# A change to a kernel

A Trainium2 kernel in Tile for eight cores. Each change is traced through the code before it is run; then its result is given, and at the end why.

## The inputs

From the reference program:

~~~python
D_MODEL = 1024
BATCH = 1
SEQ = 256
DEPTH = 2
N_HEADS = 16
HEAD_DIM = D_MODEL // N_HEADS
N_KV_GROUPS = 4
HEADS_PER_GROUP = N_HEADS // N_KV_GROUPS
N_BRANCH = 3
CMP_LEN = 32
CMP_STRIDE = 16
CMP_HIDDEN = 4 * HEAD_DIM
SLC_LEN = 64
SLC_TOP_N = 16
WINDOW = 512
Q_BLOCK = 64
D_FF = 2816
CONV_WIDTH = 3
RMS_EPS = 1e-6
NEG_INF = -1e30
FORCE_SCORE = 1e30
kernel_name = "yoco_shortconv_nsa_macaron_trunk"
_drawn_inputs = setup_float32
def setup_float32(seed: int = 0) -> dict:
    key = jax.random.key(0)
    ks = jax.random.split(key, 20)
    f32 = jnp.float32
    D = D_MODEL
    n_a = DEPTH // 2
    n_b = DEPTH - n_a
    kv_cols = N_BRANCH * 2 * N_KV_GROUPS * HEAD_DIM
    def dense(k, shape, fan_in):
        return jax.random.normal(k, shape, f32) * fan_in ** -0.5
    def small(k, shape, s):
        return jax.random.normal(k, shape, f32) * s
    return {
        "x": jax.random.normal(ks[0], (BATCH, SEQ, D), f32),
        "c": jax.random.normal(ks[1], (BATCH, D), f32),
        "ada_w": dense(ks[2], (DEPTH, D, 9 * D), D),
        "ada_b": small(ks[3], (DEPTH, 9 * D), 0.01),
        "norm_g": 1.0 + small(ks[4], (DEPTH, 3, 2, D), 0.05),
        "ffn_w_in": dense(ks[5], (DEPTH, 2, D, 2 * D_FF), D),
        "ffn_w_out": dense(ks[6], (DEPTH, 2, D_FF, D), D_FF),
        "a_w_in": dense(ks[7], (n_a, D, 3 * D), D),
        "a_conv": dense(ks[8], (n_a, CONV_WIDTH, D), CONV_WIDTH),
        "a_w_out": dense(ks[9], (n_a, D, D), D),
        "kv_norm_g": 1.0 + small(ks[10], (D,), 0.05),
        "kv_ada_w": dense(ks[11], (D, 2 * D), D),
        "kv_ada_b": small(ks[12], (2 * D,), 0.01),
        "kv_w": dense(ks[13], (D, kv_cols), D),
        "cmp_pos": small(ks[14], (2, CMP_LEN, HEAD_DIM), 0.1),
        "cmp_w1": dense(ks[15], (2, CMP_LEN * HEAD_DIM, CMP_HIDDEN), CMP_LEN * HEAD_DIM),
        "cmp_w2": dense(ks[16], (2, CMP_HIDDEN, HEAD_DIM), CMP_HIDDEN),
        "b_w_in": dense(ks[17], (n_b, D, N_HEADS * HEAD_DIM + N_BRANCH * N_HEADS), D),
        "b_w_out": dense(ks[18], (n_b, N_HEADS * HEAD_DIM, D), N_HEADS * HEAD_DIM),
    }
def setup_float32(seed=0):
    import zlib
    import numpy as np
    out = dict(_drawn_inputs(seed))
    spreads = {}
    factors = {'ada_b': 2.838, 'kv_norm_g': 3.079, 'kv_ada_b': 8.0, 'cmp_pos': 9.158}
    for name, (base, spread) in spreads.items():
        noise = np.random.default_rng([zlib.crc32(name.encode()), seed]).standard_normal(out[name].shape)
        drawn = base * np.exp(spread * noise) if base else spread * noise
        out[name] = jnp.asarray(drawn.astype(out[name].dtype))
    for name, factor in factors.items():
        out[name] = (out[name] * factor).astype(out[name].dtype)
    return out
def setup_inputs():
    return {k: jnp.asarray(v).astype(jnp.bfloat16) for k, v in setup_float32(0).items()}
~~~

## The kernel

This version passes the check below.

~~~python
import math
import concourse.bass as bass
from concourse import mybir
BF = mybir.dt.bfloat16
F32 = mybir.dt.float32
ALU = mybir.AluOpType
ACT = mybir.ActivationFunctionType
AX = mybir.AxisListType
GROUPS = [list(range(8))]
W8 = ("core_a", "core_b", "hbm")
D = 1024
NEG = -1e30
EPS = 1e-6
def input_shard_spec():
    return {
        "ffn_w_out": (None, None, W8, None),
        "a_w_out": (None, W8, None),
        "b_w_out": (None, W8, None),
        "a_conv": (None, None, W8),
        "kv_ada_w": (None, W8),
        "cmp_w1": ("hbm", None, None),
        "cmp_w2": ("hbm", None, None),
        "cmp_pos": ("hbm", None, None),
    }
class K:
    def __init__(self, tc, ins, outs):
        self.tc, self.nc = tc, tc.nc
        full = lambda v: v[tuple(slice(None) for _ in v.shape)]
        self.ins = {k: full(v) for k, v in ins.items()}
        self.out = full(outs[0])
    def t(self, shape, dt, name, pool=None):
        return (pool or self.cp).tile(shape, dt, name=name)
    def ps(self, tag, shape, dt=F32):
        return self.pp[tag].tile(shape, dt, name="ps_" + tag)
    def load(self, out, in_):
        return self.nc.sync.dma_start(out=out, in_=in_)
    def exchange(self, dst, src, pace=0, **pat):
        cc = self.cc
        sem = self.sems.pop(0)
        inc = cc.remote_dma_broadcast_einops(dst, src, remote_sem=sem, **pat)
        if pace and self.queue:
            self.pump(pace, self.nc.gpsimd.nop())
        cc.wait_inc(sem, inc, acquire=[dst])
    def buffers(self):
        self.yr = [[self.t([128, 1024], BF, f"y_rcv{a}{i}") for i in range(2)] for a in range(2)]
        self.hr = [[self.t([128, 8, 8, 16], BF, f"h_rcv{a}{i}") for i in range(2)] for a in range(2)]
        self.kr = [self.t([128, 8, 8, 16], BF, f"k_rcv{a}") for a in range(2)]
        self.mr = {(l, s): self.t([128, 8, 3], F32, f"m_rcv{l}{s}") for l in range(2) for s in range(3)}
        self.mkr = self.t([128, 8, 2], F32, "mk_rcv")
        self.cr = self.t([128, 8, 16], BF, "c_rcv")
        every = self.yr[0] + self.yr[1] + self.hr[0] + self.hr[1] + self.kr + list(self.mr.values()) + [self.mkr, self.cr]
        full = lambda v: v[tuple(slice(None) for _ in v.shape)]
        return [full(v) for v in every]
    def sigmoid(self, out, z, scale=1.0):
        nc = self.nc
        nc.vector.tensor_scalar_max(out, z, -40.0 / scale)
        nc.scalar.activation(out, out, ACT.Exp, scale=-scale)
        nc.scalar.activation(out, out, ACT.Ln, bias=1.0)
        return nc.scalar.activation(out, out, ACT.Exp, scale=-1.0)
    def rsqrt(self, y, ss):
        self.nc.scalar.activation(y, ss, ACT.Ln, scale=1.0 / D, bias=self.eps[:])
        self.nc.scalar.activation(y, y, ACT.Exp, scale=-0.5)
    def load_vecs(self):
        nc, ins = self.nc, self.ins
        v1 = self.t([128, 128], BF, "v1")
        v2 = self.t([128, 128], BF, "v2")
        v3 = self.t([128, 128], BF, "v3")
        rows = lambda ap, n: ap.rearrange(n + " (c q) -> (" + n + " c) q", q=128)
        self.load(v1[0:8, :], rows(ins["c"], "b"))
        self.load(v1[8:104, :], ins["norm_g"].rearrange("l s j (c q) -> (l s j c) q", q=128))
        self.load(v2[0:72, :], rows(ins["ada_b"][0:1], "b"))
        self.v = (v1, v2, v3)
    def load_late_vecs(self):
        ins, v3 = self.ins, self.v[2]
        rows = lambda ap, n: ap.rearrange(n + " (c q) -> (" + n + " c) q", q=128)
        self.q(0.1, v3[0:72, :], rows(ins["ada_b"][1:2], "b"))
        self.q(0.1, v3[72:80, :], ins["kv_norm_g"].rearrange("(c q) -> c q", q=128))
        self.q(0.1, v3[80:96, :], ins["kv_ada_b"].rearrange("(c q) -> c q", q=128))
        self.q(0.1, v3[96:99, :], ins["a_conv"][0])
        self.q(0.1, v3[99:115, :], ins["cmp_pos"].rearrange("k (j l) d -> (k j) (l d)", l=2))
    def consts(self):
        nc = self.nc
        ident = self.t([128, 128], BF, "ident")
        nc.gpsimd.memset(ident[:], 0.0)
        nc.gpsimd.affine_select(out=ident[:], in_=ident[:], compare_op=ALU.not_equal, fill=1.0, base=0, pattern=[[-1, 128]], channel_multiplier=1)
        self.ident = ident
        self.eps = self.t([128, 1], F32, "eps")
        nc.vector.memset(self.eps[:], EPS)
        self.ones = self.t([128, 128], BF, "ones")
        nc.vector.memset(self.ones[:], 1.0)
        selr = self.t([128, 16], F32, "selr")
        nc.vector.reduce_sum(selr[:], ident[:].rearrange("p (r j) -> p j r", j=16), axis=AX.X)
        self.identf = self.t([6, 6], F32, "identf")
        nc.vector.tensor_copy(self.identf[:], ident[0:6, 0:6])
        self.sel = self.t([128, 16], BF, "sel")
        nc.vector.tensor_copy(self.sel[:], selr[:])
    def late_consts(self):
        nc = self.nc
        mask = self.t([128, 128], BF, "mask")
        nc.gpsimd.memset(mask[:], 0.0)
        nc.gpsimd.affine_select(out=mask[:], in_=mask[:], compare_op=ALU.is_ge, fill=NEG, base=0, pattern=[[-1, 128]], channel_multiplier=1)
        self.mask = mask
        self.cmask = []
        for a in range(2):
            m = self.t([128, 16], BF, f"cmask{a}")
            nc.gpsimd.memset(m[:], 0.0)
            nc.gpsimd.affine_select(out=m[:], in_=m[:], compare_op=ALU.is_ge, fill=NEG, base=a * 128 - 31, pattern=[[-16, 16]], channel_multiplier=1)
            self.cmask.append(m)
        yield
        self.valid = self.t([128, 1], F32, "valid")
        nc.gpsimd.memset(self.valid[:], 1.0)
        nc.gpsimd.affine_select(out=self.valid[:], in_=self.valid[:], compare_op=ALU.is_ge, fill=0.0, base=-31, pattern=[[0, 1]], channel_multiplier=1)
        it = self.t([128, 544], F32, "iota")
        nc.gpsimd.iota(it[:, 0:256], pattern=[[1, 256]], base=0, channel_multiplier=0, allow_small_or_imprecise_dtypes=True)
        nc.gpsimd.iota(it[:, 256:512], pattern=[[1, 256]], base=0, channel_multiplier=0, allow_small_or_imprecise_dtypes=True)
        nc.gpsimd.iota(it[:, 512:528], pattern=[[16, 16]], base=31, channel_multiplier=0, allow_small_or_imprecise_dtypes=True)
        nc.gpsimd.iota(it[:, 528:544], pattern=[[1, 16]], base=1, channel_multiplier=0, allow_small_or_imprecise_dtypes=True)
        yield
        slope = self.t([128, 16], F32, "slope")
        nc.scalar.activation(slope[:], it[:, 528:544], ACT.Exp, scale=-0.5 * math.log(2.0))
        own = self.t([128, 2], F32, "slope_own")
        nc.vector.tensor_copy(own[:], slope[:, bass.ds(self.pid_v * 2, 2)])
        hi = self.t([128, 2], BF, "slope_hi")
        nc.vector.tensor_copy(hi[:], own[:])
        lo = self.t([128, 2], BF, "slope_lo")
        nc.vector.tensor_tensor(lo[:], own[:], hi[:], ALU.subtract)
        self.qa, self.ka = [], []
        for j in range(2):
            q = self.t([128, 256], BF, f"qa{j}")
            k = self.t([128, 528], BF, f"ka{j}")
            nc.gpsimd.memset(q[:], 0.0)
            nc.gpsimd.memset(k[:], 0.0)
            r = 64 if j == 0 else 0
            for off, s in ((0, hi), (32, lo)):
                nc.vector.tensor_copy(q[r + off:r + off + 1, :], s[r + off:r + off + 1, j:j + 1].to_broadcast([1, 256]))
                nc.vector.tensor_copy(k[r + off:r + off + 1, :], it[r + off:r + off + 1, 0:528])
            self.qa.append(q)
            self.ka.append(k)
            yield
    def q(self, us, out, in_):
        self.queue.append((us, out, in_))
    def pump(self, us, after=None):
        while self.queue and us > 0:
            t, out, in_ = self.queue.pop(0)
            i = self.load(out, in_)
            if after is not None:
                self.tc.add_manual_dep(i.ins, after.ins.name, mybir.DependencyInfo(mybir.DependencyClass.Sync, mybir.DependencyReason.DATA), reason="load pacing")
            us -= t
    def load_ada(self, layer, sub):
        w = self.ap_.tile([128, 8, 384], BF, name="ada_w")
        src = self.ins["ada_w"][layer].rearrange("(k p) f -> p k f", p=128)
        for k in range(0, 8, 4):
            self.q(1.2, w[:, k:k + 4], src[:, k:k + 4, bass.ds(self.pid_s * 384 + sub * 3072, 384)])
        self.ada_w[layer, sub] = w
    def load_ffn(self, layer, i):
        nc, ins = self.nc, self.ins
        w = self.t([128, 8, 2, 352], BF, f"win{layer}{i}")
        src = ins["ffn_w_in"][layer, i].rearrange("(k p) f -> p k f", p=128)
        for g in range(2):
            for k in range(0, 8, 4):
                self.q(1.1, w[:, k:k + 4, g, :], src[:, k:k + 4, bass.ds(self.pid_s * 352 + g * 2816, 352)])
        wo = self.t([128, 3, D], BF, f"wout{layer}{i}")
        self.q(0.8, wo[:, 0, :], ins["ffn_w_out"][layer, i, 0:128])
        self.q(0.8, wo[:, 1, :], ins["ffn_w_out"][layer, i, 128:256])
        self.q(0.7, wo[0:96, 2, :], ins["ffn_w_out"][layer, i, 256:352])
        return w, wo
    def load_conv(self):
        ins = self.ins
        w = self.t([128, 8, 3, 128], BF, "wconv")
        src = ins["a_w_in"][0].rearrange("(k p) f -> p k f", p=128)
        for j in (1, 2, 0):
            for k in range(0, 8, 4):
                self.q(0.75, w[:, k:k + 4, j, :], src[:, k:k + 4, bass.ds(self.pid_s * 128 + j * 1024, 128)])
        wo = self.t([128, 1, D], BF, "wconvo")
        self.q(0.8, wo[:, 0, :], ins["a_w_out"][0])
        return w, wo
    def load_kv(self):
        ins = self.ins
        wa = self.t([128, 8, 256], BF, "kvada")
        for k in range(0, 8, 4):
            self.q(0.8, wa[:, k:k + 4], ins["kv_ada_w"].rearrange("(k p) f -> p k f", p=128)[:, k:k + 4])
        src = ins["kv_w"].rearrange("(k p) f -> p k f", p=128)
        g = (self.pid_s // 2) * 64
        wk = self.t([128, 8, 2, 64], BF, "wk")
        wv = self.t([128, 8, 2, 64], BF, "wv")
        wc = self.t([128, 8, 64], BF, "wc")
        self.kvq = []
        self.kvq.append((0.8, wc[:], src[:, :, bass.ds(g + (self.pid_s % 2) * 256, 64)]))
        for b in range(2):
            self.kvq.append((0.8, wk[:, :, b, :], src[:, :, bass.ds(g + (b + 1) * 512, 64)]))
            self.kvq.append((0.8, wv[:, :, b, :], src[:, :, bass.ds(g + (b + 1) * 512 + 256, 64)]))
        w1 = self.t([128, 16, 256], BF, "cmpw1")
        for j in range(0, 16, 4):
            self.kvq.append((0.8, w1[:, j:j + 4], ins["cmp_w1"][0].rearrange("(j p) h -> p j h", p=128)[:, j:j + 4]))
        w2 = self.t([128, 2, 64], BF, "cmpw2")
        self.kvq.append((0.2, w2[:], ins["cmp_w2"][0].rearrange("(j p) h -> p j h", p=128)))
        return wa, wk, wv, wc, w1, w2
    def load_nsa(self):
        ins = self.ins
        src = ins["b_w_in"][0].rearrange("(k p) f -> p k f", p=128)
        wq = self.t([128, 8, 128], BF, "wq")
        for k in range(0, 8, 4):
            self.q(0.75, wq[:, k:k + 4], src[:, k:k + 4, bass.ds(self.pid_s * 128, 128)])
        wga = self.t([128, 8, 48], BF, "wga")
        self.q(0.6, wga[:], src[:, :, 1024:1072])
        wo = self.t([128, 1, D], BF, "wnsao")
        self.q(0.8, wo[:, 0, :], ins["b_w_out"][0])
        return wq, wga, wo
    def start_late(self):
        self.vt3 = self.vec(2, 115)
    def matvec(self, w, n):
        p = self.ps("sm", [128, n])
        for i in range(n):
            for k in range(8):
                self.nc.tensor.matmul(p[:, i:i + 1], w[:, k, i * 128:(i + 1) * 128], self.sc[:, k:k + 1], start=(k == 0), stop=(k == 7))
        return p
    def mods(self, layer, sub, pace=0):
        nc = self.nc
        V = nc.vector
        kv = (layer, sub) == (1, 0)
        p = self.matvec(self.ada_w[layer, sub], 3)
        mine = self.t([128, 3], F32, f"modm{layer}{sub}")
        V.tensor_copy(mine[:], p[:])
        every = self.mr[layer, sub]
        self.exchange(every[:], mine[:], 0 if kv else pace, repeat="R p f -> S p R f")
        if kv:
            p = self.matvec(self.w_kv[0], 2)
            mine = self.t([128, 2], F32, "modmk")
            V.tensor_copy(mine[:], p[:])
            self.exchange(self.mkr[:], mine[:], pace, repeat="R p f -> S p R f")
        yield
        m = self.t([128, 24], F32, f"mod{layer}{sub}")
        bias = (self.vt2 if layer == 0 else self.vt3)[:, sub * 24:sub * 24 + 24]
        V.tensor_tensor(m[:], every[:].rearrange("p r f -> p (r f)"), bias, ALU.add)
        gi = 8 + ((layer * 3 + sub) * 2) * 8
        A = self.t([128, 8], F32, f"modA{layer}{sub}")
        V.scalar_tensor_tensor(A[:], m[:, 8:16], 1.0, self.vt1[:, gi:gi + 8], ALU.add, ALU.mult)
        gt = self.t([128, 8], F32, f"modG{layer}{sub}")
        V.scalar_tensor_tensor(gt[:], m[:, 16:24], 1.0 if sub == 1 else 0.5, self.vt1[:, gi + 8:gi + 16], ALU.mult, ALU.mult)
        self.M[layer, sub] = A, m[:, 0:8], gt
        if kv:
            m = self.t([128, 16], F32, "modk")
            V.tensor_tensor(m[:], self.mkr[:].rearrange("p r f -> p (r f)"), self.vt3[:, 80:96], ALU.add)
            A = self.t([128, 8], F32, "modAk")
            V.scalar_tensor_tensor(A[:], m[:, 8:16], 1.0, self.vt3[:, 72:80], ALU.add, ALU.mult)
            self.mkv = A, m[:, 0:8]
        yield
    def vec(self, i, n):
        p = self.ps("sm", [128, 128], BF)
        self.nc.tensor.transpose(p[:, 0:n], self.v[i][0:n, :], self.ident[0:n, 0:n])
        o = self.t([128, 128], F32, f"vt{i + 1}")
        self.nc.vector.tensor_copy(o[:, 0:n], p[:, 0:n])
        return o
    def start_c(self):
        s = self.t([128, 8], F32, "cs")
        self.sigmoid(s[:], self.vt1[:, 0:8])
        self.sc = self.t([128, 8], BF, "sc")
        self.nc.vector.tensor_tensor(self.sc[:], s[:], self.vt1[:, 0:8], ALU.mult)
    def start_x(self):
        nc = self.nc
        xf = [self.t([128, D], BF, f"xf{a}") for a in range(2)]
        xo = self.t([32, D], BF, "xo")
        pid = nc.scalar.partition_id()
        for a in range(2):
            nc.scalar.dma_start(out=xf[a][:], in_=self.ins["x"][0, a * 128:a * 128 + 128])
        for a in range(2):
            nc.scalar.dma_start(out=xo[16 * a:16 * a + 16, :], in_=self.ins["x"][0, bass.ds(pid * 16 + a * 128, 16), :])
        self.xf, self.xo = xf, xo
    def start_norm(self):
        nc = self.nc
        for a in range(2):
            xa = self.xf[a][:]
            sq = self.wp.tile([128, D], BF, name="x_fin")
            ss = self.t([128, 1], F32, f"x_ss{a}")
            nc.scalar.activation(sq[:], xa, ACT.Square, accum_out=ss[:])
            r = self.t([128, 1], F32, f"x_r{a}")
            self.rsqrt(r[:], ss[:])
            if a == 0:
                self.vt1 = self.vec(0, 104)
                self.start_c()
            xn = self.wp.tile([128, D], BF, name="x_out")
            nc.vector.tensor_scalar_mul(xn[:], xa, r[:])
            p = self.ps(f"b{a}", [128, 8, 128], BF)
            for c in range(8):
                nc.tensor.transpose(p[:, c, :], xn[:, c * 128:(c + 1) * 128], self.ident[:])
            h = self.t([128, 8, 128], BF, f"xh{a}")
            nc.vector.tensor_copy(h[:, 0:4], p[:, 0:4])
            nc.scalar.copy(h[:, 4:8], p[:, 4:8])
            self.xh.append(h)
            yield
        p = self.ps("b2", [128, 8, 32], BF)
        for c in range(8):
            nc.tensor.transpose(p[:, c, :], self.xo[:, c * 128:(c + 1) * 128], self.ident[0:32, 0:32])
        self.x = []
        for a in range(2):
            x = self.xp[a].tile([128, 8, 16], F32, name=f"x{a}")
            nc.vector.tensor_copy(x[:], p[:, :, 16 * a:16 * a + 16])
            self.x.append(x)
    def start_h(self, a, A, B):
        nc = self.nc
        h = self.hp.tile([128, 8, 128], BF, name="h0")
        for c in (0, 2, 1, 4, 3, 6, 5, 7):
            if c % 2 and c < 7:
                nc.scalar.activation(h[:, c, :], self.xh[a][:, c, :], ACT.Identity, scale=A[:, c:c + 1], bias=B[:, c:c + 1])
            else:
                nc.vector.tensor_scalar(h[:, c, :], self.xh[a][:, c, :], A[:, c:c + 1], B[:, c:c + 1], ALU.mult, ALU.add)
        return lambda k: h[:, k, :]
    def front_ffn(self, a, h, w, res):
        nc = self.nc
        win = w[0]
        V, S = nc.vector, nc.scalar
        hid = self.wp.tile([128, 3, 128], BF, name="f_h")
        size = (128, 128, 96)
        e = [self.wp.tile([128, 128], F32, name=f"f_e{m}")[0:size[m]] for m in range(3)]
        g = [None] * 3
        def mm(p, j, m):
            for k in range(8):
                nc.tensor.matmul(p, win[:, k, j, m * 128:m * 128 + size[m]], h(k), start=(k == 0), stop=(k == 7))
        def clamp(m):
            g[m] = self.ps(f"b{m}", [128, 128])[0:size[m]]
            mm(g[m], 0, m)
            V.tensor_scalar_max(e[m], g[m], -40.0)
        def exp(m):
            S.activation(e[m], e[m], ACT.Exp, scale=-1.0)
        def ln(m):
            S.activation(e[m], e[m], ACT.Ln, bias=1.0)
        def sig(m):
            return S.activation(e[m], e[m], ACT.Exp, scale=-1.0)
        def gate(m):
            V.tensor_tensor(e[m], e[m], g[m], ALU.mult)
        def up(m):
            u = self.ps(("b3", "y1", "b0")[m], [128, 128])[0:size[m]]
            mm(u, 1, m)
            return u
        def mul(m, u):
            V.tensor_tensor(hid[0:size[m], m], e[m], u, ALU.mult)
        clamp(0)
        exp(0)
        clamp(1)
        yield
        ln(0)
        exp(1)
        clamp(2)
        last = sig(0)
        if w is self.stages[0][3]:
            self.pump(2.3, last)
        yield
        ln(1)
        gate(0)
        u0 = up(0)
        yield
        sig(1)
        u1 = up(1)
        gate(1)
        yield
        exp(2)
        mul(0, u0)
        u2 = up(2)
        yield
        ln(2)
        mul(1, u1)
        yield
        sig(2)
        gate(2)
        mul(2, u2)
        yield
        res.extend([(hid[:, 0, :], 128), (hid[:, 1, :], 128), (hid[0:96, 2, :], 96)])
    def front_conv(self, a, h, w, res):
        nc = self.nc
        def mm(p, j):
            for k in range(8):
                nc.tensor.matmul(p, w[0][:, k, j, :], h(k), start=(k == 0), stop=(k == 7))
        if a == 0:
            self.cv = self.t([128, 258], F32, "conv_v")
            nc.vector.memset(self.cv[:, 0:2], 0.0)
        V = nc.vector
        pc = self.ps("b0", [128, 128])
        mm(pc[:], 1)
        cs = self.wp.tile([128, 128], F32, name="c_s")
        nc.scalar.copy(cs[:], pc[:])
        pu = self.ps("b1", [128, 128])
        mm(pu[:], 2)
        o = 128 * a
        v = self.cv
        V.tensor_tensor(v[:, o + 2:o + 130], cs[:], pu[:], ALU.mult)
        yield
        pb = self.ps("b2", [128, 128])
        mm(pb[:], 0)
        y = self.wp.tile([128, 128], F32, name="c_y")
        cw = self.vt3[:, 96:99]
        V.tensor_scalar_mul(y[:], v[:, o:o + 128], cw[:, 0:1])
        yield
        V.scalar_tensor_tensor(y[:], v[:, o + 1:o + 129], cw[:, 1:2], y[:], ALU.mult, ALU.add)
        yield
        V.scalar_tensor_tensor(y[:], v[:, o + 2:o + 130], cw[:, 2:3], y[:], ALU.mult, ALU.add)
        b = self.wp.tile([128, 128], BF, name="c_b")
        V.tensor_tensor(b[:], y[:], pb[:], ALU.mult)
        yield
        res.append((b[:], 128))
    def kv_proj(self, a, h):
        nc = self.nc
        wa, wk, wv, wc, w1, w2 = self.w_kv
        o = 128 * a
        if a == 0:
            self.vtok = self.t([128, 2, 2, 64], BF, "vtok")
            self.kvc = self.t([128, 256], BF, "kvc")
            self.wkd = self.t([128, 8, 2, 2, 64], BF, "wkd")
            self.wcd = self.t([128, 8, 2, 64], BF, "wcd")
            for j in range(2):
                nc.gpsimd.tensor_copy(self.wkd[:, :, :, j, :], wk[:])
                nc.gpsimd.tensor_copy(self.wcd[:, :, j, :], wc[:])
        pk = self.ps("b0", [128, 2, 128])
        pc = self.ps("b1", [128, 128])
        pv = self.ps("b2", [128, 128])
        for b in range(2):
            for k in range(8):
                nc.tensor.matmul(pk[:, b, :], self.wkd[:, k, b].rearrange("p j d -> p (j d)"), h(k), start=(k == 0), stop=(k == 7))
        for k in range(8):
            nc.tensor.matmul(pc[:], self.wcd[:, k].rearrange("p j d -> p (j d)"), h(k), start=(k == 0), stop=(k == 7))
        for k in range(8):
            nc.tensor.matmul(pv[:], wv[:, k].rearrange("p b d -> p (b d)"), h(k), start=(k == 0), stop=(k == 7))
        for j in range(2):
            s = slice(64 * j, 64 * j + 64)
            dst = self.ka[j][s, 0:512].rearrange("p (b t) -> p b t", b=2)[:, :, o:o + 128]
            nc.vector.tensor_copy(dst, pk[s])
        vT = self.wp.tile([128, 128], BF, name="v_T")
        nc.scalar.copy(vT[:], pv[:])
        pt = self.ps("b3", [128, 128], BF)
        nc.tensor.transpose(pt[:], vT[:], self.ident[:])
        nc.scalar.copy(self.vtok[:, a].rearrange("p b d -> p (b d)"), pt[:])
        nc.vector.tensor_copy(self.kvc[0:64, o:o + 128], pc[0:64])
        if a == 0:
            nc.vector.tensor_copy(self.kvc[64:128, 0:127], pc[64:128, 1:128])
        else:
            nc.vector.tensor_copy(self.kvc[64:128, 127:255], pc[64:128])
    def kv_cmp(self):
        nc = self.nc
        wa, wk, wv, wc, w1, w2 = self.w_kv
        pos = self.t([128, 16], BF, "posb")
        nc.vector.tensor_copy(pos[:], self.vt3[:, 99:115])
        pb = self.ps("sm", [128, 2])
        for m in range(2):
            for j in range(16):
                nc.tensor.matmul(pb[:, m:m + 1], w1[:, j, m * 128:(m + 1) * 128], pos[:, j:j + 1], start=(j == 0), stop=(j == 15))
        bias = self.t([128, 2], F32, "cmpb")
        nc.vector.tensor_copy(bias[:], pb[:])
        ph = self.ps("sm", [128, 2, 16])
        for m in range(2):
            for j in range(16):
                nc.tensor.matmul(ph[:, m, 0:15], w1[:, j, m * 128:(m + 1) * 128], self.kvc[:, 2 * j:2 * j + 225:16], start=(j == 0), stop=(j == 15))
        x = self.t([128, 2, 16], F32, "cmp_x")
        nc.vector.memset(x[:], 0.0)
        for m in range(2):
            nc.vector.tensor_scalar_add(x[:, m, 0:15], ph[:, m, 0:15], bias[:, m:m + 1])
        x2 = self.t([128, 2, 16], F32, "cmp_x2")
        nc.vector.tensor_tensor(x2[:], x[:], x[:], ALU.mult)
        nc.vector.tensor_scalar(x2[:], x2[:], 0.044715, 1.0, ALU.mult, ALU.add)
        nc.vector.tensor_tensor(x2[:], x2[:], x[:], ALU.mult)
        s = self.t([128, 2, 16], F32, "cmp_s")
        self.sigmoid(s[:], x2[:], scale=2.0 * math.sqrt(2.0 / math.pi))
        hid = self.t([128, 2, 16], BF, "cmp_h")
        nc.vector.tensor_tensor(hid[:], s[:], x[:], ALU.mult)
        w2d = self.t([128, 2, 2, 64], BF, "w2d")
        for j in range(2):
            nc.gpsimd.tensor_copy(w2d[:, :, j, :], w2[:])
        po = self.ps("sm", [128, 16])
        for m in range(2):
            nc.tensor.matmul(po[:], w2d[:, m].rearrange("p j d -> p (j d)"), hid[:, m, :], start=(m == 0), stop=(m == 1))
        mine = self.t([128, 16], BF, "cmp_mine")
        nc.vector.memset(mine[:], 0.0)
        nc.vector.tensor_copy(mine[:, 0:15], po[:, 0:15])
        self.exchange(self.cr[:], mine[:], repeat="R p f -> S p R f")
    def cmp_out(self):
        nc = self.nc
        every = self.cr
        two = self.t([128, 2, 16], BF, "cmp_two")
        nc.vector.tensor_copy(two[:], every[:, bass.ds((self.pid_v // 2) * 2, 2), :])
        for j in range(2):
            s = slice(64 * j, 64 * j + 64)
            nc.vector.tensor_copy(self.ka[j][s, 512:528], two[s, 0, :])
        pv = self.ps("sm", [16, 64], BF)
        nc.tensor.transpose(pv[:], two[0:64, 1, :], self.ident[0:64, 0:64])
        self.vcmp = self.t([16, 64], BF, "vcmp")
        nc.vector.tensor_copy(self.vcmp[:], pv[:])
    def front_nsa(self, a, h, w, res):
        nc = self.nc
        wq, wga, wo = w
        o = 128 * a
        n = a + 1
        nk = 128 * n
        if a == 0:
            self.wg = self.t([128, 8, 3, 2], BF, "wg")
            nc.vector.tensor_copy(self.wg[:], wga[:].rearrange("p k (b i) -> p k b i", b=3)[:, :, :, bass.ds(self.pid_v * 2, 2)])
        V, S = nc.vector, nc.scalar
        pq = self.ps("b2", [128, 128])
        for k in range(8):
            nc.tensor.matmul(pq[:], wq[:, k, :], h(k), start=(k == 0), stop=(k == 7))
        for j in range(2):
            s = slice(64 * j, 64 * j + 64)
            V.tensor_scalar_mul(self.qa[j][s, o:o + 128], pq[s, :], 0.125)
        pg = self.ps("b3", [6, 128])
        for k in range(8):
            nc.tensor.matmul(pg[:], self.wg[:, k].rearrange("p b j -> p (b j)"), h(k), start=(k == 0), stop=(k == 7))
        sgT = self.wp.tile([6, 128], F32, name="n_sg")
        self.sigmoid(sgT[:], pg[:])
        yield
        nm = self.wp.tile([128, 3, 2], F32, name="n_m")
        sm = self.wp.tile([128, 3, 2], F32, name="n_s")
        p = self.wp.tile([128, 2, 528], BF, name="n_p")
        for j in range(2):
            sc = self.ps(f"b{j}", [128, 2, 256])
            for b in range(2):
                nc.tensor.matmul(sc[:, b, 0:nk], self.qa[j][:, o:o + 128], self.ka[j][:, 256 * b:256 * b + nk], start=True, stop=False)
                nc.tensor.matmul(sc[:, b, o:o + 128], self.ident[:], self.mask[:], start=False, stop=True)
            V.reduce_max(nm[:, 1:3, j], sc[:, :, 0:nk], axis=AX.X, negate=True)
            for b in range(2):
                S.activation(p[:, j, 256 * b:256 * b + nk], sc[:, b, 0:nk], ACT.Exp, bias=nm[:, 1 + b, j:j + 1], accum_out=sm[:, 1 + b, j:j + 1])
            yield
        if a == 0:
            self.cmp_out()
        pc = self.ps("b3", [128, 2, 16])
        for j in range(2):
            nc.tensor.matmul(pc[:, j, :], self.qa[j][:, o:o + 128], self.ka[j][:, 512:528], start=True, stop=False)
            nc.tensor.matmul(pc[:, j, :], self.ident[:], self.cmask[a][:], start=False, stop=True)
        V.reduce_max(nm[:, 0, :], pc[:], axis=AX.X, negate=True)
        for j in range(2):
            S.activation(p[:, j, 512:528], pc[:, j, :], ACT.Exp, bias=nm[:, 0, j:j + 1], accum_out=sm[:, 0, j:j + 1])
        sg = self.ps("b2", [128, 6])
        nc.tensor.transpose(sg[:], sgT[:], self.identf[:])
        wt = self.wp.tile([128, 3, 2], F32, name="n_w")
        V.tensor_scalar_max(sm[:], sm[:], 1e-30)
        V.reciprocal(sm[:], sm[:])
        V.tensor_tensor(wt[:].rearrange("p b j -> p (b j)"), sm[:].rearrange("p b j -> p (b j)"), sg[:], ALU.mult)
        if a == 0:
            V.tensor_scalar_mul(wt[:, 0, :], wt[:, 0, :], self.valid[:])
        yield
        po = self.ps("y1", [128, 128])
        pT = [self.wp.tile([128, 5, 128], BF, name="n_pT") for j in range(2)]
        for j in range(2):
            pt = self.ps(f"b{2 + j}", [128, 5, 128], BF)
            for b in range(2):
                V.tensor_scalar_mul(p[:, j, 256 * b:256 * b + nk], p[:, j, 256 * b:256 * b + nk], wt[:, 1 + b, j:j + 1])
            V.tensor_scalar_mul(p[:, j, 512:528], p[:, j, 512:528], wt[:, 0, j:j + 1])
            for b in range(2):
                for i in range(n):
                    nc.tensor.transpose(pt[:, b * n + i, :], p[:, j, 256 * b + 128 * i:256 * b + 128 * i + 128], self.ident[:])
            nc.tensor.transpose(pt[0:16, 4, :], p[:, j, 512:528], self.ident[:])
            S.copy(pT[j][:, 0:2 * n], pt[:, 0:2 * n])
            S.copy(pT[j][0:16, 4], pt[0:16, 4])
            yield
        for j in range(2):
            s = slice(64 * j, 64 * j + 64)
            for b in range(2):
                for i in range(n):
                    nc.tensor.matmul(po[s, :], self.vtok[:, i, b, :], pT[j][:, b * n + i, :], start=(b == 0 and i == 0), stop=False)
            nc.tensor.matmul(po[s, :], self.vcmp[:], pT[j][0:16, 4, :], start=False, stop=True)
        oT = self.wp.tile([128, 128], BF, name="n_oT")
        V.tensor_copy(oT[:], po[:])
        yield
        res.append((oT[:], 128))
    def send_y(self, a, hid, wo, pace):
        nc = self.nc
        snd = self.sp.tile([128, 2, 512], BF, name="y_snd")
        n = len(hid)
        def mm(f):
            y = self.ps(f"y{f}", [128, 512])
            for i in range(n):
                hh, kk = hid[i]
                nc.tensor.matmul(y[:], hh, wo[0:kk, i, f * 512:(f + 1) * 512], start=(i == 0), stop=(i == n - 1))
            return y
        y = mm(0)
        nc.vector.tensor_copy(snd[:, 0, 0:256], y[:, 0:256])
        nc.scalar.copy(snd[:, 0, 256:512], y[:, 256:512])
        y = mm(1)
        nc.vector.tensor_copy(snd[:, 1, 0:256], y[:, 0:256])
        nc.scalar.copy(snd[:, 1, 256:512], y[:, 256:512])
        yield
        rcv = self.yr[a][0]
        self.yr[a].reverse()
        self.exchange(rcv[:], snd[:].rearrange("p a b -> p (a b)"), pace, rearrange="R (S t) f -> S (R t) f")
        self.rcv[a] = rcv
    def reduce(self, a):
        r = self.ps("sm", [128, 8, 16])
        for c in range(8):
            self.nc.tensor.matmul(r[:, c, :], self.rcv[a][:, c * 128:(c + 1) * 128], self.sel[:], start=True, stop=True)
        return r
    def sumsq(self, sq):
        ss = self.ps("sm", [128, 16])
        for c in range(8):
            self.nc.tensor.matmul(ss[:], self.ones[:], sq[:, c, :], start=(c == 0), stop=(c == 7))
        r = self.wp.tile([128, 16], F32, name="r_r")
        return ss, r
    def rln(self, ss, r):
        self.nc.scalar.activation(r[:], ss[:], ACT.Ln, scale=1.0 / D, bias=self.eps[:])
    def rexp(self, r):
        self.nc.scalar.activation(r[:], r[:], ACT.Exp, scale=-0.5)
        return r[:].unsqueeze(1).to_broadcast([128, 8, 16])
    def colb(self, v):
        return v.unsqueeze(2).to_broadcast([128, 8, 16])
    def residual(self, a, gate):
        nc = self.nc
        r = self.reduce(a)
        sq = self.wp.tile([128, 8, 16], BF, name="y_sq")
        nc.scalar.activation(sq[:], r[:], ACT.Square)
        yg = self.wp.tile([128, 8, 16], F32, name="y_g")
        nc.vector.tensor_tensor(yg[:], r[:], self.colb(gate[:]), ALU.mult)
        yield
        ss, r = self.sumsq(sq)
        self.rln(ss, r)
        yield
        nc.vector.tensor_tensor(yg[:], yg[:], self.rexp(r), ALU.mult)
        yield
        x = self.xp[a].tile([128, 8, 16], F32, name=f"x{a}")
        nc.vector.tensor_tensor(x[:], yg[:], self.x[a][:], ALU.add)
        self.x[a] = x
        yield
    def send_h(self, a, nxt, res):
        nc = self.nc
        mods = self.M[nxt]
        mkv = self.mkv if nxt == (1, 0) else None
        x = self.x[a]
        sq = self.wp.tile([128, 8, 16], BF, name="h_sq")
        nc.scalar.activation(sq[:], x[:], ACT.Square)
        xa = self.wp.tile([128, 8, 16], F32, name="h_xa")
        nc.vector.tensor_tensor(xa[:], x[:], self.colb(mods[0][:]), ALU.mult)
        yield
        ss, r = self.sumsq(sq)
        yield
        self.rln(ss, r)
        stats = self.rexp(r)
        res.append(self.send_mod(self.next_h(a), xa, stats, mods[1], False))
        if mkv:
            xk = self.wp.tile([128, 8, 16], F32, name="h_xk")
            nc.vector.tensor_tensor(xk[:], x[:], self.colb(mkv[0][:]), ALU.mult)
            res.append(self.send_mod(self.kr[a], xk, stats, mkv[1], False))
    def next_h(self, a):
        self.hr[a].reverse()
        return self.hr[a][0]
    def send_mod(self, every, xa, stats, B, paced):
        nc = self.nc
        nc.vector.tensor_tensor(xa[:], xa[:], stats, ALU.mult)
        h = self.sp.tile([128, 8, 16], BF, name="h_snd")
        nc.vector.tensor_tensor(h[:], xa[:], self.colb(B), ALU.add)
        self.exchange(every[:].rearrange("p r c t -> p r (c t)"), h[:].rearrange("p c t -> p (c t)"), paced * self.budget, repeat="R p f -> S p R f")
        return lambda k: every[:, :, k, :]
    def finish(self, a):
        nc = self.nc
        xb = self.sp.tile([128, 8, 16], BF, name="h_snd")
        nc.vector.tensor_copy(xb[:], self.x[a][:])
        every = self.next_h(a)
        self.exchange(every[:].rearrange("p r c t -> p r (c t)"), xb[:].rearrange("p c t -> p (c t)"), repeat="R p f -> S p R f")
        yield
        xr = self.wp.tile([128, 8, 128], BF, name="x_fin")
        p = self.ps(f"b{a}", [128, 8, 128], BF)
        for c in range(8):
            nc.vector.tensor_copy(xr[:, c, :].rearrange("p (r t) -> p r t", r=8), every[:, :, c, :])
            nc.tensor.transpose(p[:, c, :], xr[:, c, :], self.ident[:])
        o = self.wp.tile([128, 8, 128], BF, name="x_out")
        nc.vector.tensor_copy(o[:, 0:4], p[:, 0:4])
        nc.scalar.copy(o[:, 4:8], p[:, 4:8])
        nc.sync.dma_start(out=self.out[0, a * 128:(a + 1) * 128, :], in_=o[:].rearrange("p c q -> p (c q)"))
    def front(self, i, a, h):
        l, s, kind, w = self.stages[i]
        hid = []
        yield from kind(a, h, w, hid)
        yield from self.send_y(a, hid, w[-1], self.budget if a == 1 or i + 1 == len(self.stages) else 0)
    def chain(self, i, a, res):
        l, s = self.stages[i][:2]
        nxt = self.stages[i + 1][:2] if i + 1 < len(self.stages) else None
        yield from self.residual(a, self.M[l, s][2])
        if nxt:
            yield from self.send_h(a, nxt, res)
        else:
            yield from self.finish(a)
    def spin(self, n):
        p = self.ps("y0", [128, 512])
        for i in range(n):
            self.nc.tensor.matmul(p[:].rearrange("p (a b) -> p a b", a=4), self.ones[:], self.ident[:].unsqueeze(1).to_broadcast([128, 4, 128]), start=True, stop=True)
    def weave(self, pattern, **gens):
        for c in pattern:
            next(gens[c], None)
        for g in gens.values():
            for _ in g:
                pass
    def run(self):
        nc, tc = self.nc, self.tc
        nc.scalar.preload_act_table_set("natural_log_exp_and_others")
        self.pid_s = nc.sync.partition_id()
        self.pid_v = nc.vector.partition_id()
        self.queue, self.ada_w, self.rcv, self.M = [], {}, [None, None], {}
        self.mkv = None
        self.budget = 4.4
        self.load_vecs()
        self.start_x()
        self.load_ada(0, 0)
        w00 = self.load_ffn(0, 0)
        for _ in range(4):
            self.pump(0.01)
        self.load_ada(0, 1)
        self.load_late_vecs()
        wc = self.load_conv()
        self.load_ada(0, 2)
        w01 = self.load_ffn(0, 1)
        self.load_ada(1, 0)
        self.w_kv = self.load_kv()
        w10 = self.load_ffn(1, 0)
        self.queue += self.kvq
        self.load_ada(1, 1)
        wn = self.load_nsa()
        self.load_ada(1, 2)
        w11 = self.load_ffn(1, 1)
        self.consts()
        self.stages = [
            (0, 0, self.front_ffn, w00),
            (0, 1, self.front_conv, wc),
            (0, 2, self.front_ffn, w01),
            (1, 0, self.front_ffn, w10),
            (1, 1, self.front_nsa, wn),
            (1, 2, self.front_ffn, w11),
        ]
        E = mybir.EngineType
        with tc.manual_schedule(engines={E.PE, E.Pool, E.SP, E.DVE, E.Activation}):
            shared = self.buffers()
            with tc.collective(replica_groups=GROUPS, shared_outs=shared, sems=34) as cc:
                self.cc, self.sems = cc, list(cc.sems)
                self.main()
    def main(self):
        self.xh = []
        norm = self.start_norm()
        next(norm)
        mod = self.mods(0, 0, 7.0)
        next(mod)
        for _ in norm:
            pass
        self.vt2 = self.vec(1, 72)
        for _ in mod:
            pass
        self.spin(4)
        A, B, _ = self.M[0, 0]
        h = [self.start_h(a, A, B) for a in range(2)]
        hkv = [None, None]
        n = len(self.stages)
        late = self.late_consts()
        next(late)
        done = iter(())
        prev, mod = None, done
        for i in range(n):
            for a in range(2):
                res = []
                if i == 3 and a == 0:
                    self.weave("", L=late)
                f = self.front(i, a, h[a])
                pat = "FCFCFCFCMFCLFCFCF"
                if i == 1:
                    pat = "FCFCFCFCFMLCCC"
                if (i, a) == (n - 1, 1):
                    pat = "FCFCFCFCFCFFFF"
                c = self.chain(*prev, res) if prev else done
                self.weave(pat, F=f, C=c, M=mod, L=late if i in (1, 2) else done)
                if res:
                    h[prev[1]] = res[0]
                    if len(res) > 1:
                        hkv[prev[1]] = res[1]
                if (i, a) == (0, 0):
                    self.start_late()
                prev, mod = (i, a), done
                if a == 0 and i + 1 < n:
                    mod = self.mods(*self.stages[i + 1][:2], self.budget)
                    next(mod)
                self.spin(2)
                if i == 3:
                    self.kv_proj(a, hkv[a])
                    if a == 1:
                        self.kv_cmp()
        self.weave("", C=self.chain(*prev, []))
def kernel(tc, ins, outs):
    k = K(tc, ins, outs)
    PS = bass.MemoryType.PSUM
    with tc.tile_pool(name="cp", bufs=1) as cp, tc.tile_pool(name="ap", bufs=2) as ap_, tc.tile_pool(name="wp", bufs=2) as wp, \
            tc.tile_pool(name="sp", bufs=3) as sp, tc.tile_pool(name="hp", bufs=2) as hp, \
            tc.tile_pool(name="xp0", bufs=2) as xp0, tc.tile_pool(name="xp1", bufs=2) as xp1, \
            tc.tile_pool(name="ps_b", bufs=1, space=PS) as pb, tc.tile_pool(name="ps_s", bufs=2, space=PS) as psm:
        k.cp, k.ap_, k.wp, k.sp, k.hp, k.xp = cp, ap_, wp, sp, hp, (xp0, xp1)
        k.pp = {"b0": pb, "b1": pb, "b2": pb, "b3": pb, "y0": pb, "y1": pb, "sm": psm}
        k.run()
~~~

## The check

Each version is built for the chip and then run in the instruction-level simulator with its race detector on. The run must end, and the outputs must be finite and agree with the reference within bounds. A version can fail by a data race, a semaphore race, a deadlock, NaN or inf, wrong values, a read of memory that it has not written, or a refusal by the build. The simulator fills memory that was never written with NaN and refuses most reads of bytes that still belong to an earlier tile. Tile gives a tile its slot at its first write; tiles of one tag take their slots in the order in which the code first writes them, while other ready work may be reordered; a deadlock over slots is found when the kernel is built. The race detector takes semaphore waits and drains, with what follows from them, as order. Queue order serves between TensorE's matmuls and transposes, except in the row-tile case below; on another engine it does not order a compute instruction's write after an earlier compute instruction's read, whatever the distance. It also counts as data races, when nothing orders them, two engines on one PSUM bank and 32-partition quadrant, reads included; two matmuls from different row tiles of one tiling mode into one bank and quadrant; and two Pool instructions in which different Q7 cores both read or both write the same 16 partitions, the cores being counted from each operand's start partition. A wait on an engine's compute instruction covers its earlier compute instructions. Most reads of SBUF or PSUM bytes last written under another tensor's name are refused, padding included.

## Change 1, to the kernel above

~~~diff
--- before.py
+++ after.py
@@ -66,12 +66,13 @@
         v2 = self.t([128, 128], BF, "v2")
         v3 = self.t([128, 128], BF, "v3")
         rows = lambda ap, n: ap.rearrange(n + " (c q) -> (" + n + " c) q", q=128)
-        self.load(v1[0:8, :], rows(ins["c"], "b"))
-        self.load(v1[8:104, :], ins["norm_g"].rearrange("l s j (c q) -> (l s j c) q", q=128))
+        v0 = self.t([8, 128], BF, "v0")
+        self.load(v0[:], rows(ins["c"], "b"))
+        self.load(v1[0:96, :], ins["norm_g"].rearrange("l s j (c q) -> (l s j c) q", q=128))
         self.load(v2[0:72, :], rows(ins["ada_b"][0:1], "b"))
-        self.v = (v1, v2, v3)
+        self.v = (v0, v1, v2, v3)
     def load_late_vecs(self):
-        ins, v3 = self.ins, self.v[2]
+        ins, v3 = self.ins, self.v[3]
         rows = lambda ap, n: ap.rearrange(n + " (c q) -> (" + n + " c) q", q=128)
         self.q(0.1, v3[0:72, :], rows(ins["ada_b"][1:2], "b"))
         self.q(0.1, v3[72:80, :], ins["kv_norm_g"].rearrange("(c q) -> c q", q=128))
@@ -207,7 +208,7 @@
         self.q(0.8, wo[:, 0, :], ins["b_w_out"][0])
         return wq, wga, wo
     def start_late(self):
-        self.vt3 = self.vec(2, 115)
+        self.vt3 = self.vec(3, 115)
     def matvec(self, w, n):
         p = self.ps("sm", [128, n])
         for i in range(n):
@@ -232,7 +233,7 @@
         m = self.t([128, 24], F32, f"mod{layer}{sub}")
         bias = (self.vt2 if layer == 0 else self.vt3)[:, sub * 24:sub * 24 + 24]
         V.tensor_tensor(m[:], every[:].rearrange("p r f -> p (r f)"), bias, ALU.add)
-        gi = 8 + ((layer * 3 + sub) * 2) * 8
+        gi = ((layer * 3 + sub) * 2) * 8
         A = self.t([128, 8], F32, f"modA{layer}{sub}")
         V.scalar_tensor_tensor(A[:], m[:, 8:16], 1.0, self.vt1[:, gi:gi + 8], ALU.add, ALU.mult)
         gt = self.t([128, 8], F32, f"modG{layer}{sub}")
@@ -248,14 +249,15 @@
     def vec(self, i, n):
         p = self.ps("sm", [128, 128], BF)
         self.nc.tensor.transpose(p[:, 0:n], self.v[i][0:n, :], self.ident[0:n, 0:n])
-        o = self.t([128, 128], F32, f"vt{i + 1}")
+        o = self.t([128, 128], F32, f"vt{i}")
         self.nc.vector.tensor_copy(o[:, 0:n], p[:, 0:n])
         return o
     def start_c(self):
+        c = self.vec(0, 8)
         s = self.t([128, 8], F32, "cs")
-        self.sigmoid(s[:], self.vt1[:, 0:8])
+        self.sigmoid(s[:], c[:, 0:8])
         self.sc = self.t([128, 8], BF, "sc")
-        self.nc.vector.tensor_tensor(self.sc[:], s[:], self.vt1[:, 0:8], ALU.mult)
+        self.nc.vector.tensor_tensor(self.sc[:], s[:], c[:, 0:8], ALU.mult)
     def start_x(self):
         nc = self.nc
         xf = [self.t([128, D], BF, f"xf{a}") for a in range(2)]
@@ -266,29 +268,29 @@
         for a in range(2):
             nc.scalar.dma_start(out=xo[16 * a:16 * a + 16, :], in_=self.ins["x"][0, bass.ds(pid * 16 + a * 128, 16), :])
         self.xf, self.xo = xf, xo
-    def start_norm(self):
-        nc = self.nc
-        for a in range(2):
-            xa = self.xf[a][:]
-            sq = self.wp.tile([128, D], BF, name="x_fin")
-            ss = self.t([128, 1], F32, f"x_ss{a}")
-            nc.scalar.activation(sq[:], xa, ACT.Square, accum_out=ss[:])
-            r = self.t([128, 1], F32, f"x_r{a}")
-            self.rsqrt(r[:], ss[:])
-            if a == 0:
-                self.vt1 = self.vec(0, 104)
-                self.start_c()
-            xn = self.wp.tile([128, D], BF, name="x_out")
-            nc.vector.tensor_scalar_mul(xn[:], xa, r[:])
-            p = self.ps(f"b{a}", [128, 8, 128], BF)
-            for c in range(8):
-                nc.tensor.transpose(p[:, c, :], xn[:, c * 128:(c + 1) * 128], self.ident[:])
-            h = self.t([128, 8, 128], BF, f"xh{a}")
-            nc.vector.tensor_copy(h[:, 0:4], p[:, 0:4])
-            nc.scalar.copy(h[:, 4:8], p[:, 4:8])
-            self.xh.append(h)
-            yield
-        p = self.ps("b2", [128, 8, 32], BF)
+    def start_norm(self, a):
+        nc = self.nc
+        xa = self.xf[a][:]
+        sq = self.wp.tile([128, D], BF, name="x_fin")
+        ss = self.t([128, 1], F32, f"x_ss{a}")
+        nc.scalar.activation(sq[:], xa, ACT.Square, accum_out=ss[:])
+        yield
+        r = self.t([128, 1], F32, f"x_r{a}")
+        self.rsqrt(r[:], ss[:])
+        xn = self.wp.tile([128, D], BF, name="x_out")
+        nc.vector.tensor_scalar_mul(xn[:], xa, r[:])
+        p = self.ps(("b3", "y1")[a], [128, 8, 128], BF)
+        for c in range(8):
+            nc.tensor.transpose(p[:, c, :], xn[:, c * 128:(c + 1) * 128], self.ident[:])
+        yield
+        h = self.t([128, 8, 128], BF, f"xh{a}")
+        nc.vector.tensor_copy(h[:, 0:4], p[:, 0:4])
+        nc.scalar.copy(h[:, 4:8], p[:, 4:8])
+        self.xh.append(h)
+        yield
+    def start_own(self):
+        nc = self.nc
+        p = self.ps("sm", [128, 8, 32], BF)
         for c in range(8):
             nc.tensor.transpose(p[:, c, :], self.xo[:, c * 128:(c + 1) * 128], self.ident[0:32, 0:32])
         self.x = []
@@ -299,12 +301,12 @@
     def start_h(self, a, A, B):
         nc = self.nc
         h = self.hp.tile([128, 8, 128], BF, name="h0")
+        self.h0[a] = lambda k: h[:, k, :]
         for c in (0, 2, 1, 4, 3, 6, 5, 7):
             if c % 2 and c < 7:
                 nc.scalar.activation(h[:, c, :], self.xh[a][:, c, :], ACT.Identity, scale=A[:, c:c + 1], bias=B[:, c:c + 1])
             else:
                 nc.vector.tensor_scalar(h[:, c, :], self.xh[a][:, c, :], A[:, c:c + 1], B[:, c:c + 1], ALU.mult, ALU.add)
-        return lambda k: h[:, k, :]
     def front_ffn(self, a, h, w, res):
         nc = self.nc
         win = w[0]
@@ -342,7 +344,7 @@
         exp(1)
         clamp(2)
         last = sig(0)
-        if w is self.stages[0][3]:
+        if a == 0 and w is self.stages[0][3]:
             self.pump(2.3, last)
         yield
         ln(1)
@@ -396,6 +398,7 @@
         b = self.wp.tile([128, 128], BF, name="c_b")
         V.tensor_tensor(b[:], y[:], pb[:], ALU.mult)
         yield
+        self.spin(2)
         res.append((b[:], 128))
     def kv_proj(self, a, h):
         nc = self.nc
@@ -684,17 +687,17 @@
                 pass
     def run(self):
         nc, tc = self.nc, self.tc
-        nc.scalar.preload_act_table_set("natural_log_exp_and_others")
         self.pid_s = nc.sync.partition_id()
         self.pid_v = nc.vector.partition_id()
         self.queue, self.ada_w, self.rcv, self.M = [], {}, [None, None], {}
         self.mkv = None
         self.budget = 4.4
+        self.start_x()
+        nc.scalar.preload_act_table_set("natural_log_exp_and_others")
         self.load_vecs()
-        self.start_x()
         self.load_ada(0, 0)
         w00 = self.load_ffn(0, 0)
-        for _ in range(4):
+        for _ in range(3):
             self.pump(0.01)
         self.load_ada(0, 1)
         self.load_late_vecs()
@@ -725,19 +728,28 @@
                 self.cc, self.sems = cc, list(cc.sems)
                 self.main()
     def main(self):
-        self.xh = []
-        norm = self.start_norm()
-        next(norm)
-        mod = self.mods(0, 0, 7.0)
+        self.xh, self.h0 = [], [None, None]
+        norm = [self.start_norm(a) for a in range(2)]
+        next(norm[0])
+        self.start_c()
+        next(norm[0])
+        next(norm[0])
+        mod = self.mods(0, 0, 8.0)
         next(mod)
-        for _ in norm:
-            pass
-        self.vt2 = self.vec(1, 72)
-        for _ in mod:
-            pass
+        next(norm[1])
+        next(norm[1])
+        self.vt1 = self.vec(1, 96)
+        self.vt2 = self.vec(2, 72)
         self.spin(4)
-        A, B, _ = self.M[0, 0]
-        h = [self.start_h(a, A, B) for a in range(2)]
+        next(mod)
+        self.start_h(0, *self.M[0, 0][0:2])
+        h = self.h0
+        def begin():
+            next(norm[1])
+            yield
+            self.start_h(1, *self.M[0, 0][0:2])
+            yield
+            self.start_own()
         hkv = [None, None]
         n = len(self.stages)
         late = self.late_consts()
@@ -755,7 +767,9 @@
                     pat = "FCFCFCFCFMLCCC"
                 if (i, a) == (n - 1, 1):
                     pat = "FCFCFCFCFCFFFF"
-                c = self.chain(*prev, res) if prev else done
+                if i == 0 and a == 0:
+                    pat = "FFCFCFFFCFF"
+                c = self.chain(*prev, res) if prev else begin()
                 self.weave(pat, F=f, C=c, M=mod, L=late if i in (1, 2) else done)
                 if res:
                     h[prev[1]] = res[0]
~~~

### Trace

1. Hunks in order.
- `load_vecs`: new `v0` [8,128] takes `c`. `v1[0:96]` takes `norm_g`. `self.v` has four entries.
- `load_late_vecs`/`start_late`: index 3 for `v3`.
- `mods`: `gi` loses the offset 8.
- `vec`: names become `vt0`..`vt3`. `start_c` transposes `v0` itself.
- `start_norm(a)`: one generator per half, three yields, banks `b3` and `y1` instead of `b0`/`b1`. `start_own` uses an `sm` slot instead of `b2`.
- `start_h` stores its lambda in `self.h0[a]`.
- `front_ffn`: `self.pump(2.3, last)` now only for `a == 0`.
- `front_conv`: `self.spin(2)` on `y0`.
- `run`: `start_x` before the table preload; three single pumps instead of four.
- `main`: new order, `mods(0, 0, 8.0)`, generator `begin()`, pattern `"FFCFCFFFCFF"`.

2. Vectors. `norm_g` is 2·3·2·8 = 96 rows. The last `gi` is 5·2·8 = 80, so columns 80:96 are read; `vec(1, 96)` writes 0:96. `vec(0, 8)` transposes `v0[0:8]`, fully loaded, and `start_c` reads `c[:, 0:8]`. The names are distinct: `vt0` to `vt3` each arise once. `vt3` columns keep their rows. Closed by `self.v = (v0, v1, v2, v3)`.

3. Does any generator run out of order? `norm[0]` gets three nexts: square, transposes into `b3`, copies and append of `xh[0]`. `norm[1]` gets two in `main`, and the third in `begin`, which appends `xh[1]` before `start_h(1, ...)`. `mods(0,0)` gets its second `next` after `vt1` and `vt2` exist, so `M[0,0]` is set before `start_h(0, ...)`. At (0,1) the `h[1]` argument is read after the (0,0) weave has drained `begin`. Closed.

4. Can the banks block under the fixed order? `y1` holds the half-1 transposes until C1. Trips of the pattern: F1 takes `b0`,`b1`; F2 takes `b2`; C1 copies out of `y1`; F3 `up(0)` takes `b3`, already copied out by `norm[0]`; C2; F4 `up(1)` takes `y1`, free since C1; F5 `up(2)` takes `b0` after `gate(0)` in F3. A [128,8,128] bf16 tile is 2048 bytes, one bank; `start_own` needs 512 bytes of `sm`. `spin(2)` in `front_conv` takes `y0`, whose earlier tile was read out by the previous `send_y`. No cycle here.

5. Load pacing. A queued load is emitted only when a pump pops it, so two pump changes (four singles to three, and the (0,1) pump gone, against 7.0 to 8.0) shift what is written before each reader. Does each weight still get its DMA first? Queue costs: ada00 1.2×2; win00 1.1×4; wout00 .8 .8 .7; ada01 1.2×2; late .1×5; wconv .75×6; wconvo .8; ada02 1.2×2; win01 1.1×4; wout01 .8 .8 .7; ada10 1.2×2; kvada .8×2; win10 1.1×4; wout10 .8 .8 .7; kvq .8×9 and .2; ada11 1.2×2. The kvq order is `wc`, `wk`/`wv` twice, four `w1`, `w2`.

6. First trips of the new version.
- Three singles: ada00, one win00.
- `mods(0,0)`, 8.0: 3.3 + 2.3 + 2.4 = 8.0, so through ada01 (rounding may add one late vector).
- (0,0) `front_ffn`, 2.3: the late vectors and three wconv. `v3` is complete before `start_late`.
- `mods(0,1)`, whose matvec needs ada01: present. Then 4.4: 2.25 + .8 + 1.2 = 4.25, .15 left, so ada02's second half too.
- (0,1): no pump in `front_ffn`. `send_y` at `a == 1`, 4.4: four win01, sum 4.4; rounding may pop one wout01.

7. Middle trips, without that extra item.
- `mods(0,2)` after (1,0): ada02 present. 4.4: 2.3 + 2.4 = 4.7, through ada10.
- (1,1): kvada 1.6, three win10, 4.9.
- `mods(1,0)` after (2,0): ada10 and kvada present. The first exchange has pace 0; the second pumps 4.4: 1.1 + 2.3 = 3.4, `wc` 4.2, `wk` 5.0.
- (2,1): 4.4: six items, `wv`, `wk`, `wv`, three `w1`, 4.8.
Left at the head: the last `w1`, `w2`, then ada11.

8. With the extra item at (0,1): `mods(0,2)` 1.5 + 2.4 + .8 = 4.7; (1,1) .8 + 4.4 = 5.2; `mods(1,0)` 2.3 + 2.4 = 4.7, through the first `wv`; (2,1) six items, `wk`, `wv`, four `w1`. Left at the head: `w2`, then ada11. Rounding does not rescue it.

9. Who reads ada11 next? After the weave of (3,0), `mod = self.mods(*self.stages[i + 1][:2], self.budget)` is `mods(1,1)`, and `next(mod)` begins with `self.matvec(self.ada_w[layer, sub], 3)`. Between (2,1)'s `send_y` and this line, (3,0) has pace 0 because `a == 0`; the `w is self.stages[0][3]` test is false for `w10`; `send_mod` gets `paced` False, so its pace is 0; `finish` is not reached. No pump runs. The matvec reads all eight k rows of a tile that no emitted instruction has written; its DMAs come only from the pump inside that same `mods`, after the matvec.

10. The same count for the old code, as a check of the arithmetic. Four singles and 7.0 reach the late vectors; (0,0) 2.3 takes three wconv; `mods(0,1)` ends after ada02; (0,1) 2.3 takes three win01; its `send_y` 1.1 + 2.3 + 1.2 = 4.6; `mods(0,2)` 1.2 + 1.6 + 2.2 = 5.0; (1,1) 2.2 + 2.3 = 4.5; `mods(1,0)` six kvq, 4.8; (2,1) three `w1` 2.4, `w2` 2.6, ada11 3.8 then 5.0. Both halves of ada11 are emitted just in time. The removed (0,1) pump carried that margin.

11. Remaining places. At (3,0) `kv_proj` needs `wc`, `wk`, `wv`: emitted by (2,1) in both counts. `preload_act_table_set` now follows DMA issues on the scalar queue but still precedes every activation.

12. Weighing. Vectors, banks and generator order close. The missing write of `ada_w[1,1]` is certain, because emission order is fixed by the Python pumps. The tile gets its slot at its first write, and the first access is a matmul read: memory never written, or another `ada_w` tile's bytes in that slot. The forecast is a refused read of unwritten memory; a builder complaint over the slotless tile is the less likely form, and NaN would only follow from the same read.

Verdict before the run: it reads memory that it has not written, or goes out of bounds (chance of passing: 4 in 100).

### Result

The version read memory that it had not written, or went out of bounds.

~~~text
concourse.bass_interp.WorkerFailure: Worker process crashed during simulation: 1 (exit code 1), 2 (exit code 1), 3 (exit code 1), 4 (exit code 1), 5 (exit code 1), 6 (exit code 1), 7 (exit code 1), 8 (exit code 1)
Worker 1 raised RuntimeError: Attempt to read data for sbuf tensor ada_w_163 (id: 31) accessed memory that's potentially conflicting with
- ada_w_151 (line 151, id: 19)
(The other workers' errors are in this exception's `raised`, and on stderr.)
~~~

## Trying a fix

Step 9 found this: the matvec in `mods(1, 1)` reads a tile without data, here `ada_w_163`, whose bytes `ada_w_151` still holds. Step 10 names the setting line, `if a == 0 and w is self.stages[0][3]:`; only its lost 2.3 pump needs restoring.

~~~diff
--- before.py
+++ after.py
@@ -345,5 +345,5 @@
         clamp(2)
         last = sig(0)
-        if a == 0 and w is self.stages[0][3]:
+        if w is self.stages[0][3]:
             self.pump(2.3, last)
         yield
~~~

After `mods(0, 1)` the queue head again stands behind ada02, in the old and the patched version alike, whatever the rounding among the late vectors. From there every pump matches the passing kernel, so both halves of ada11 precede their matvec. Tiles and space stay as they were. The remaining risk is a fault in the new opening, in `begin` or its bank reuse, which the crash may have hidden; steps 3 and 4 hold there. Chance of passing: 90 in 100.

The patched version passed the check.

The pass confirms that restoring the (0,1) pump supplies the missing loads; the patched version was not run on a chip. The patch cures the fault and adds no more order than the passing kernel had. It gives up one part of the change, the limit of that pump to `a == 0`. A pump, or a larger budget, at another place before `mods(1, 1)` could also have emitted both halves.

## Why change 1 failed

A tile must be written, by an instruction emitted earlier, before a matmul reads it. The rule comes from the check, which also refuses most reads of bytes that still belong to an earlier tile. Before the change, the extra 2.3 at (0,1) protected these lines. By the code a chip would be harmed (not run): no load precedes the matvec, so it would multiply by whatever the slot holds, likely the (0,2) weights.

The trace in hindsight. The forecast was right. Steps 7 to 9 decided it, and step 10's count of the old code also holds. The passing run of the patched version bears out its last sentence, on the removed (0,1) pump.

Step 4 is false in "whose earlier tile was read out by the previous `send_y`": the latest earlier `y0` tile is written by main's own `self.spin(2)` after the weave, and nothing reads it. It is a TensorE write before another TensorE write, so the verdict stands.

The result settles step 12's open choice: the slot held another `ada_w` tile's bytes, the (0,2) one by the count of tiles in creation order. It also shows that the build let the read of the unwritten tile through.

To carry over. When a change removes or resizes a budgeted `pump`, replay the queue item by item up to the first read of each tile it loads, since a load not yet popped gives the reader nothing to wait for.
